# Reordering the start of the MLP up-projection: operand splits on ACT and DVE, weight sums on Pool, and the matching semaphore counts

A Trainium2 kernel in raw Bass, reviewed for correctness before it was run.

## The reference

~~~python
import jax, jax.numpy as jnp
from jax import lax
import numpy as np
D_MODEL = 1024
BATCH = 1
SEQ = 1024
DEPTH = 1
CHUNK = 64
QUERY_BLOCK = 128
FOX_HEAD_DIM = 64
N_FOX_HEADS = (D_MODEL // 2) // FOX_HEAD_DIM
D_FOX = N_FOX_HEADS * FOX_HEAD_DIM
GDN_HEAD_DIM = 128
N_GDN_HEADS = (D_MODEL // 2) // GDN_HEAD_DIM
D_GDN = N_GDN_HEADS * GDN_HEAD_DIM
D_MIX = D_FOX + D_GDN
CONV_K = 4
D_FF = 4 * D_MODEL
EPS = 1e-6
PROJ_SIZES = (D_FOX, D_FOX, D_FOX, N_FOX_HEADS, D_GDN, D_GDN, D_GDN, N_GDN_HEADS, N_GDN_HEADS, D_GDN)
D_PROJ = sum(PROJ_SIZES)
kernel_name = "fox_gdn_hymba_sandwich_block"
def rms_norm(x, w):
    xf = x.astype(jnp.float32)
    y = xf * lax.rsqrt(jnp.mean(xf * xf, axis=-1, keepdims=True) + EPS)
    return (y * w.astype(jnp.float32)).astype(x.dtype)
def causal_depthwise_conv(x, w):
    k, c = w.shape
    return lax.conv_general_dilated(
        x, w[:, None, :].astype(x.dtype), window_strides=(1,), padding=[(k - 1, 0)],
        dimension_numbers=("NWC", "WIO", "NWC"), feature_group_count=c)
def forgetting_attention(q, k, v, log_f):
    b, s, h, d = q.shape
    scale = d ** -0.5
    cum = jnp.cumsum(log_f, axis=1).transpose(0, 2, 1)
    outs = []
    for i in range(s // QUERY_BLOCK):
        qs, qe = i * QUERY_BLOCK, (i + 1) * QUERY_BLOCK
        qb = q[:, qs:qe]
        kb = k[:, :qe]
        vb = v[:, :qe]
        logits = jnp.einsum("bqhd,bkhd->bhqk", qb, kb).astype(jnp.float32) * scale
        logits = logits + cum[:, :, qs:qe, None] - cum[:, :, None, :qe]
        mask = jnp.arange(qe)[None, :] <= (qs + jnp.arange(QUERY_BLOCK))[:, None]
        logits = jnp.where(mask, logits, -jnp.inf)
        p = jax.nn.softmax(logits, axis=-1)
        outs.append(jnp.einsum("bhqk,bkhd->bqhd", p.astype(v.dtype), vb))
    return jnp.concatenate(outs, axis=1)
def gated_delta_chunked(q, k, v, g, beta):
    b, s, h, dk = q.shape
    dv = v.shape[-1]
    n = s // CHUNK
    def to_chunks(t):
        return t.reshape(b, n, CHUNK, h, t.shape[-1]).transpose(0, 3, 1, 2, 4)
    q, k, v = to_chunks(q), to_chunks(k), to_chunks(v)
    g = g.reshape(b, n, CHUNK, h).transpose(0, 3, 1, 2)
    beta = beta.reshape(b, n, CHUNK, h).transpose(0, 3, 1, 2)
    gc = jnp.cumsum(g, axis=-1)
    incl = jnp.tril(jnp.ones((CHUNK, CHUNK), dtype=bool))
    strict = jnp.tril(jnp.ones((CHUNK, CHUNK), dtype=bool), k=-1)
    decay = jnp.exp(jnp.where(incl, gc[..., :, None] - gc[..., None, :], -jnp.inf))
    k_beta = k * beta[..., None]
    v_beta = v * beta[..., None]
    m = jnp.where(strict, jnp.einsum("bhncd,bhnkd->bhnck", k_beta, k) * decay, 0.0)
    eye = jnp.broadcast_to(jnp.eye(CHUNK, dtype=m.dtype), m.shape)
    t_inv = lax.linalg.triangular_solve(eye + m, eye, left_side=True, lower=True,
                                        unit_diagonal=True)
    u = jnp.einsum("bhnck,bhnkv->bhncv", t_inv, v_beta)
    w = jnp.einsum("bhnck,bhnkd->bhncd", t_inv, k_beta * jnp.exp(gc)[..., None])
    a_intra = jnp.einsum("bhncd,bhnkd->bhnck", q, k) * decay
    q_dec = q * jnp.exp(gc)[..., None]
    k_dec = k * jnp.exp(gc[..., -1:] - gc)[..., None]
    g_last = jnp.exp(gc[..., -1])
    def step(state, inp):
        qd, kd, uc, wc, ac, gl = inp
        v_new = uc - jnp.einsum("bhcd,bhdv->bhcv", wc, state)
        o = jnp.einsum("bhcd,bhdv->bhcv", qd, state) + jnp.einsum("bhck,bhkv->bhcv", ac, v_new)
        state = state * gl[..., None, None] + jnp.einsum("bhcd,bhcv->bhdv", kd, v_new)
        return state, o
    def chunk_major(t):
        return jnp.moveaxis(t, 2, 0)
    state0 = jnp.zeros((b, h, dk, dv), dtype=jnp.float32)
    _, o = lax.scan(step, state0, (chunk_major(q_dec), chunk_major(k_dec), chunk_major(u),
                                   chunk_major(w), chunk_major(a_intra), chunk_major(g_last)))
    return o.transpose(1, 0, 3, 2, 4).reshape(b, s, h, dv)
def setup_inputs(seed: int = 0) -> dict:
    key = jax.random.key(seed)
    ks = jax.random.split(key, 16)
    f32 = jnp.float32
    def gain(k, n):
        return 1.0 + 0.1 * jax.random.normal(k, (n,), f32)
    x = jax.random.normal(ks[0], (BATCH, SEQ, D_MODEL), f32)
    pre_mix_norm = gain(ks[1], D_MODEL)
    w_in = jax.random.normal(ks[2], (D_MODEL, D_PROJ), f32) * D_MODEL ** -0.5
    fox_f_bias = 3.0 + 0.5 * jax.random.normal(ks[3], (N_FOX_HEADS,), f32)
    fox_out_norm = gain(ks[4], FOX_HEAD_DIM)
    gdn_conv_w = jax.random.normal(ks[5], (CONV_K, 3 * D_GDN), f32) * CONV_K ** -0.5
    gdn_a_log = jnp.log(jax.random.uniform(ks[6], (N_GDN_HEADS,), f32, 1.0, 16.0))
    dt = jnp.exp(jax.random.uniform(ks[7], (N_GDN_HEADS,), f32, np.log(1e-3), np.log(1e-1)))
    gdn_dt_bias = dt + jnp.log(-jnp.expm1(-dt))
    gdn_out_norm = gain(ks[8], GDN_HEAD_DIM)
    w_out = jax.random.normal(ks[9], (D_MIX, D_MODEL), f32) * D_MIX ** -0.5
    post_mix_norm = gain(ks[10], D_MODEL)
    pre_mlp_norm = gain(ks[11], D_MODEL)
    w_up = jax.random.normal(ks[12], (D_MODEL, D_FF), f32) * D_MODEL ** -0.5
    w_down = jax.random.normal(ks[13], (D_FF, D_MODEL), f32) * D_FF ** -0.5
    post_mlp_norm = gain(ks[14], D_MODEL)
    return {"x": x, "pre_mix_norm": pre_mix_norm, "w_in": w_in, "fox_f_bias": fox_f_bias,
            "fox_out_norm": fox_out_norm, "gdn_conv_w": gdn_conv_w, "gdn_a_log": gdn_a_log,
            "gdn_dt_bias": gdn_dt_bias, "gdn_out_norm": gdn_out_norm, "w_out": w_out,
            "post_mix_norm": post_mix_norm, "pre_mlp_norm": pre_mlp_norm, "w_up": w_up,
            "w_down": w_down, "post_mlp_norm": post_mlp_norm}
def reference(x, pre_mix_norm, w_in, fox_f_bias, fox_out_norm, gdn_conv_w, gdn_a_log,
              gdn_dt_bias, gdn_out_norm, w_out, post_mix_norm, pre_mlp_norm, w_up, w_down,
              post_mlp_norm):
    b, s, _ = x.shape
    split_at = [int(v) for v in np.cumsum(PROJ_SIZES)[:-1]]
    for _layer in range(DEPTH):
        h = rms_norm(x, pre_mix_norm)
        proj = h @ w_in
        fq, fk, fv, ff, gq, gk, gv, gb, ga, gz = jnp.split(proj, split_at, axis=-1)
        fq = fq.reshape(b, s, N_FOX_HEADS, FOX_HEAD_DIM)
        fk = fk.reshape(b, s, N_FOX_HEADS, FOX_HEAD_DIM)
        fv = fv.reshape(b, s, N_FOX_HEADS, FOX_HEAD_DIM)
        log_f = jax.nn.log_sigmoid(ff.astype(jnp.float32) + fox_f_bias.astype(jnp.float32))
        fox_o = forgetting_attention(fq, fk, fv, log_f)
        fox_o = rms_norm(fox_o, fox_out_norm).reshape(b, s, D_FOX)
        qkv = jax.nn.silu(causal_depthwise_conv(jnp.concatenate([gq, gk, gv], axis=-1), gdn_conv_w))
        qkv = qkv.astype(jnp.float32)
        cq, ck, cv = jnp.split(qkv, [D_GDN, 2 * D_GDN], axis=-1)
        cq = cq.reshape(b, s, N_GDN_HEADS, GDN_HEAD_DIM)
        ck = ck.reshape(b, s, N_GDN_HEADS, GDN_HEAD_DIM)
        cv = cv.reshape(b, s, N_GDN_HEADS, GDN_HEAD_DIM)
        cq = cq * lax.rsqrt(jnp.sum(cq * cq, axis=-1, keepdims=True) + EPS) * GDN_HEAD_DIM ** -0.5
        ck = ck * lax.rsqrt(jnp.sum(ck * ck, axis=-1, keepdims=True) + EPS)
        beta = jax.nn.sigmoid(gb.astype(jnp.float32))
        g = -jnp.exp(gdn_a_log.astype(jnp.float32)) * jax.nn.softplus(
            ga.astype(jnp.float32) + gdn_dt_bias.astype(jnp.float32))
        gdn_o = gated_delta_chunked(cq, ck, cv, g, beta)
        gate = jax.nn.silu(gz.astype(jnp.float32)).reshape(b, s, N_GDN_HEADS, GDN_HEAD_DIM)
        gdn_o = (rms_norm(gdn_o, gdn_out_norm) * gate).astype(x.dtype).reshape(b, s, D_GDN)
        mixed = jnp.concatenate([fox_o, gdn_o], axis=-1) @ w_out
        x = x + rms_norm(mixed, post_mix_norm)
        h = rms_norm(x, pre_mlp_norm)
        y = jnp.square(jax.nn.relu(h @ w_up)) @ w_down
        x = x + rms_norm(y, post_mlp_norm)
    return x
_drawn_inputs = setup_inputs
def setup_inputs(seed=0):
    import zlib
    import numpy as np
    out = dict(_drawn_inputs(seed))
    spreads = {}
    factors = {}
    for name, (base, spread) in spreads.items():
        noise = np.random.default_rng([zlib.crc32(name.encode()), seed]).standard_normal(out[name].shape)
        drawn = base * np.exp(spread * noise) if base else spread * noise
        out[name] = __import__('jax').numpy.asarray(drawn.astype(out[name].dtype))
    for name, factor in factors.items():
        out[name] = (out[name] * factor).astype(out[name].dtype)
    return out
~~~

## The kernel before

This version passed the check below.

Parts that the change does not touch are left out, as marked.

~~~python
from contextlib import ExitStack
import itertools
import concourse.bass as bass
from concourse import mybir
F32 = mybir.dt.float32
F32R = mybir.dt.float32r
BF16 = mybir.dt.bfloat16
ALU = mybir.AluOpType
ACT = mybir.ActivationFunctionType
AX_X = mybir.AxisListType.X
P = 128
SEQ = 1024
D = 1024
KT = D // P
NT = SEQ // P
HALF = SEQ // 2
D_FF = 4 * D
FT = D_FF // P
CHUNK = 128
NCHUNK = SEQ // CHUNK
FOX_HEADS, FOX_DIM = 8, 64
GDN_HEADS, GDN_DIM = 4, 128
D_GDN = GDN_HEADS * GDN_DIM
D_FOX = FOX_HEADS * FOX_DIM
TAPS = 4
EPS = 1e-6
LEVELS = 7
LOWEST = -3.0e38
FQ, FK, FV, FF = 0, D_FOX, 2 * D_FOX, 3 * D_FOX
GQ = FF + FOX_HEADS
GK, GV = GQ + D_GDN, GQ + 2 * D_GDN
GB = GQ + 3 * D_GDN
GA = GB + GDN_HEADS
GZ = GA + GDN_HEADS
BLOCKS = (FV, GZ, GQ, GK, GV, FQ, FK)
NB = len(BLOCKS)
CONV_BLOCKS = (2, 3, 4)
CQ, CK, CV, CZ = range(4)
COL = {"FQ": FQ, "FK": FK, "FV": FV, "GQ": GQ, "GK": GK, "GV": GV, "GZ": GZ}
KIND_ROW = {"GQ": 0, "GK": 1, "GV": 2, "GZ": 3, "FV": 4, "FQ": 5, "FK": 6}
PAIR_KINDS = [("FV", 0), ("GZ", 0), ("GQ", 0), ("FQ", 0), ("GK", 0), ("FK", 0), ("GV", 0),
              ("FV", 2), ("GQ", 2), ("GZ", 2), ("GK", 2), ("FQ", 2), ("GV", 2), ("FK", 2)]
NPAIR = len(PAIR_KINDS)
CONV_KIND = {"GQ": 0, "GK": 1, "GV": 2}
def pair_is_conv(f):
    return PAIR_KINDS[f][0] in CONV_KIND
CONV_PAIRS = [f for f in range(NPAIR) if pair_is_conv(f)]
PAIR_OF = {(kind, h + side): f for f, (kind, h) in enumerate(PAIR_KINDS) for side in range(2)}
ROW_CUM, ROW_BETA, ROW_G, ROW_REST = 0, 32, 64, 96
BETA, MINUS_G, G_EXP, G_REST = range(4)
HT = NT // 2
IDENT, DECAY_MASK, LEVEL_MASK = 0, 1, 2
N_CONST = 2 + LEVELS
def numbered(names):
    return {name: n + 1 for n, name in enumerate(names)}
HEAD_PREP = [
# ... lines 57 to 68 left out
NFILL_BANKS = 3
ACT_READS = ("fv", "z", "knT", "qnT", "qdT", "kbT", "X", "W")
DVE_READS = ("k", "q", "v", "N", "A", "M0", "TX", "XR", "U")
FOX_TILES = [(h, hh, qb) for h in range(GDN_HEADS) for hh in range(2) for qb in range(NT)]
NFT = len(FOX_TILES)
FOX_CHUNKS = [(i, c) for i, (_, _, qb) in enumerate(FOX_TILES) for c in range(qb // 4 + 1)]
FOX_CHUNK = {c: n for n, c in enumerate(FOX_CHUNKS)}
NFC = len(FOX_CHUNKS)
def last_chunk(i):
    return FOX_CHUNK[(i, FOX_TILES[i][2] // 4)]
PHASE, LAST_PHASE, FOX_START = 90.0, 34.0, 8.0
PLAN = {"pe": [], "act": [], "dve": [], "pool": [], "sp": []}
# ... lines 81 to 140 left out
def plan_fox():
    total, share = sum(fox_weight(i) for i in range(NFT)), 0.87
    starts, done = [], 0.0
    for i in range(NFT + 2):
        part = done / total
        starts.append(FOX_START + part / share * (GDN_HEADS * PHASE - FOX_START) if part < share
                      else GDN_HEADS * PHASE + (part - share) / (1 - share) * LAST_PHASE)
        done += fox_weight(i) if i < NFT else 2.5
    at("act", 0.0, "k_hi", 0)
# ... lines 150 to 188 left out
ORDER = {engine: [item for _, item in sorted(items, key=lambda x: x[0])] for engine, items in PLAN.items()}
def numbered_of(engine, *kinds):
    return numbered([item for item in ORDER[engine] if item[0] in kinds])
FILLS = [item[1] for item in ORDER["pe"] if item[0] == "fill"]
FILL = numbered(FILLS)
ACT_PREP = numbered_of("act", "square", "read", "gl", "decay")
DVE_PREP = numbered_of("dve", "mean", "scale", "kb", "read")
POOL_PREP = numbered_of("pool", "power", "decay", "kd", "kbg", "qd", "level", "R0")
TAILS = [item[1] for item in ORDER["pool"] if item[0] == "tail_power"]
TAIL = numbered(TAILS)
MEAN = numbered([item[1] for item in ORDER["dve"] if item[0] == "tail_mean"])
NORM_SUM = numbered_of("dve", "mean")
FOX_RR = numbered([tail for tail in MEAN if tail[0] == "fox"])
NORMS = [item[1:] for item in ORDER["dve"] if item[0] == "tail_norm"]
NORM = numbered(NORMS)
def norms_of(t):
    return max(count for (_, (_, tile)), count in NORM.items() if tile == t)
IN_PRE = 2
IN_BEFORE = [(0, 1), (1, 1), (0, 2), (1, 2)]
def in_turns(f):
    return (6, 7, 5, 4, 3) if f < IN_PRE else (1, 6, 7, 5, 2, 4, 3)
IN_SPLIT_ORDER, IN_UP_ORDER = list(IN_BEFORE), list(IN_BEFORE)
# ... lines 211 to 213 left out
IN_UP, IN_SPLIT = numbered(IN_UP_ORDER), numbered(IN_SPLIT_ORDER)
# ... lines 215 to 222 left out
def in_splits_after(f, i):
# ... lines 224 to 226 left out
    for g in range(f + 1):
        for j in in_turns(g):
            count = max(count, target)
            target = IN_SPLIT[(g + 1, j)] if (g + 1, j) not in IN_BEFORE else 0
            if (g, j) == (f, i):
                return IN_SPLIT_ORDER[count:max(count, target)]
IN_C_ORDER = ("u2", "u3", "c22", "c21", "c12")
def in_c(f, what):
    return 5 * f + IN_C_ORDER.index(what) + 1
CONV_OPS = [(side, n, tap) for side in range(2) for n in range(2) for tap in range(1, TAPS)]
CONV_SHARE = ((0, 2), (2, 4), (4, 6), (6, 8), (8, 10), (10, 11), (11, 12))
# ... lines 238 to 245 left out
def build(nc, x, pre_mix_norm, w_in, fox_f_bias, fox_out_norm, gdn_conv_w, gdn_a_log,
# ... lines 247 to 253 left out
    with ExitStack() as ctx:
        def sem(name):
            return ctx.enter_context(nc.semaphore(name))
        ps = ctx.enter_context(nc.psum_tensor("ps", [P, 8 * 512], F32))
# ... lines 258 to 261 left out
        HK = KT // 2
        FP = FT // 2
# ... lines 264 to 298 left out
        I_BT_AT = {6: 147392, 7: 163776, 5: 180160, 4: 196544, 3: 212928}
# ... lines 300 to 304 left out
        I_RING_AT = {"A": 36992, "B": 41088, "X": 32896, 6: 123136, 7: 127232, 5: 77952, 4: 86144, 3: 90240}
# ... lines 306 to 311 left out
        HALO = TAPS - 1
# ... lines 313 to 319 left out
        SET_AT = (45184, 69760)
# ... lines 321 to 338 left out
        SMALL = 143232
# ... lines 340 to 482 left out
        PARAM_LOADS = 9
        I_S_ORDER = (5, 6, 7, 3)
        I_BT = numbered([(5, 0), (3, 0), (5, 1), (3, 1), (6, 0), (7, 0), (6, 1), (7, 1), (4, 2)])
        BT_PARTS = (slice(0, 3 * P), slice(3 * P, 4 * P), slice(0, 4 * P))
        POST_ORDER = []
        for _f in range(NPAIR):
            if _f >= 1 and not pair_is_conv(_f - 1) and PAIR_KINDS[_f - 1][0] in ("GZ", "FQ"):
                POST_ORDER.append((_f - 1, 0))
            if _f >= 2 and pair_is_conv(_f - 2):
                POST_ORDER.append((_f - 2, 1))
            if _f >= 1 and not pair_is_conv(_f - 1) and PAIR_KINDS[_f - 1][0] in ("GZ", "FQ"):
                POST_ORDER.append((_f - 1, 1))
            if _f >= 1 and pair_is_conv(_f - 1):
                POST_ORDER.append((_f - 1, 0))
        POST_ORDER.append((NPAIR - 2, 1))
        POST = numbered(POST_ORDER)
# ... lines 499 to 528 left out
        proj_dram = nc.dram_tensor("proj_dram", (GDN_HEADS, len(KIND_ROW), P, SEQ), F32, kind="Internal").ap()
        act_dram = nc.dram_tensor("act_dram", (8, FP, P, HALF), F32, kind="Internal").ap()
        xn_dram = nc.dram_tensor("xn_dram", (SEQ, D), F32, kind="Internal").ap()
# ... lines 532 to 550 left out
        BT_AT = {6: 147392, 7: 163776, 5: 180160, 4: 196544, 3: 212928}
# ... lines 552 to 556 left out
        RING_AT = {"A": 36992, "B": 41088, "X": 32896, 6: 123008, 7: 131200, 5: 77952, 4: 86144, 3: 90240}
# ... lines 558 to 569 left out
        D_AT = (28800, 36992, 127104, 77952, 86144, 94336, 102528)
# ... lines 571 to 591 left out
        y_done = sem("y_done")
        x_new_ready = sem("x_new_ready")
        h2_normed = sem("h2_normed")
        h2_turned = sem("h2_turned")
# ... lines 596 to 598 left out
        t1_ready = sem("t1_ready")
        t24_ready = sem("t24_ready")
        bt_hi_ready = sem("bt_hi_ready")
        bt_lo_ready = sem("bt_lo_ready")
        s_ready = sem("s_ready")
        u_hi_ready = sem("u_hi_ready")
# ... lines 605 to 628 left out
        NPRE = 3
        BEFORE = [(0, 1), (1, 1), (0, 2), (1, 2), (2, 1), (2, 2)]
        UP_ORDER = list(BEFORE)
        SPLIT_ORDER = list(BEFORE)
# ... lines 633 to 637 left out
        UP, SPLIT = numbered(UP_ORDER), numbered(SPLIT_ORDER)
# ... lines 639 to 642 left out
        RING_BEFORE = {}
# ... lines 644 to 647 left out
        def splits_after(f, i):
# ... lines 649 to 651 left out
            for g in range(f + 1):
                for j in up_turns(g):
                    count = max(count, target)
                    target = SPLIT[(g + 1, j)] if (g + 1, j) not in BEFORE else 0
                    if (g, j) == (f, i):
                        return SPLIT_ORDER[count:max(count, target)]
        S_ORDER = (5, 6, 7, 3)
        def s_count(f, i):
            return 4 * f + S_ORDER.index(i) + 1
        def top_count(f, first=False):
            if f % 2 == 0 and not (first and f == 2):
                return f // 2 + 1
            return {1: 1, 2: 2}[f] if first else (f - 1) // 2 + 3
        def top_slot(f, first=False):
            return 1 if first and f == 2 else f % 2
        C_ORDER = ("u2", "u3", "c22", "c22r", "c21", "c21r", "c12", "c12r")
        def c_count(f, what):
            return 8 * f + C_ORDER.index(what) + 1
        def c_bank(f, which):
            return banks(4 * (f % 2) + "abcd".index(which))
        BT_ORDER = [(i, part) for part in range(2) for i in (6, 7, 5, 4, 3)]
        BT = numbered(BT_ORDER)
        BT_COLS = (slice(0, 3 * P), slice(3 * P, 4 * P))
        def up_weights(f, i):
            first = (f, i) in BEFORE
            top, bot = w_top[top_slot(f, first)], w_bot[f % 2]
            if i == 1:
                return top[:, 0:HK, :]
            if i == 2:
                return top[:, HK:KT, :]
            if i == 4:
                return bot[:, HK:KT, :]
            return s_w[:, S_ORDER.index(i), :, :]
        def wait_up_weights(eng, f, i):
            if i in (1, 2):
                first = (f, i) in BEFORE
                eng.wait_ge(top_loaded[top_slot(f, first)], 16 * (NPAIR // 2 + top_count(f, first)))
            elif i == 4:
                eng.wait_ge(bot_loaded[f % 2], 16 * (NPAIR // 2 + f // 2 + 1))
            else:
                eng.wait_ge(s_ready, s_count(f, i))
        PASSES = (1, 2, 6, 7, 5, 4, 3)
        SET_OF = (0, 0, 1, 0, 1, 0, 1)
        NSTEP = len(PASSES) * FP
        LAST = 4
        NSLOT = 3
        WD_GROUPS = [((0, 0), a, b) for a, b in ((0, 1), (1, 2), (2, 4), (4, 8), (8, 12), (12, 16))]
        WD_GROUPS += [(q, a, a + 4) for a in range(0, FP, 4) for q in ((1, 0), (1, 1), (0, 1))]
        WD_FIRST = 3
# ... lines 701 to 707 left out
        PACE = {7: (8, 2), 6: (9, 2), 4: (8 + 2 * FP, 1), 5: (9 + 3 * FP, 1)}
# ... lines 709 to 725 left out
        def _(sp):
# ... lines 727 to 828 left out
            for f in range(NPAIR):
# ... lines 830 to 839 left out
                if f >= 2 and pair_is_conv(f - 2):
                    store_pair(f - 2)
                if f >= 1 and not pair_is_conv(f - 1):
                    store_pair(f - 1)
                if f == 2:
# ... lines 845 to 883 left out
            def store_x_new(t):
                sp.wait_ge(x_new_ready, t + 1)
                sp.dma_start(xn_dram[t * P:(t + 1) * P, :], x_t[t % 2][:, :]).then_inc(xn_stored[t % 2], 16)
            def load_top(f, first=False):
# ... lines 888 to 992 left out
        def _(act):
# ... lines 994 to 1003 left out
            def i_hi(f, i):
                n, r = (f, i), in_ring_of(f, i)
                wait_i_weights(act, f, i)
                if IN_RING_BEFORE[n] is not None:
                    act.wait_ge(i_done, IN_UP[IN_RING_BEFORE[n]])
                elif r == 7:
# ... lines 1010 to 1014 left out
                nc.scalar.activation(i_ring_hi[r][:, :, :], i_weights(f, i), ACT.Copy).then_inc(i_hi_ready, 1)
            def bt_hi_part(i, part):
                cols = BT_PARTS[part]
                tiles = HT if part else HT - 1
                if i in (6, 4):
                    act.wait_ge(x_t24, 2 * tiles)
                elif i == 5:
                    act.wait_ge(x_t1, tiles)
                elif i == 7:
                    act.wait_ge(x_lo, HT + tiles)
                else:
                    act.wait_ge(x_raw, HT + tiles)
                if i == 7 and part == 0:
                    act.wait_ge(gate_w_lo_ready, 1)
                if i == 3 and part == 0:
                    act.wait_ge(x_normed, NT)
                nc.scalar.activation(i_bt_hi[i][:, :, cols], i_bt_raw[i][:, :, cols], ACT.Copy).then_inc(x_bt_hi, 1)
            def p1_out(f):
                after(act, f, 1)
                if f >= 3:
# ... lines 1035 to 1039 left out
            def side_free(f):
# ... lines 1041 to 1045 left out
                else:
                    act.wait_ge(proj_stored[f % 2], stores_of(f - 2))
            def c11_out(f):
                after(act, f, 2)
                side_free(f)
# ... lines 1051 to 1078 left out
            for t in range(NT):
# ... lines 1080 to 1092 left out
                if t == 6:
                    i_hi(0, 2)
                    p1_out(0)
            x_out(NT - 2)
            i_hi(1, 2)
            p1_out(1)
            bt_hi_part(5, 0)
            bt_hi_part(3, 0)
            x_out(NT - 1)
            bt_hi_part(5, 1)
            bt_hi_part(3, 1)
            for part in range(2):
                for i in (6, 7):
                    bt_hi_part(i, part)
            i_hi(0, 6)
            i_hi(0, 7)
            c11_out(0)
            c11_out(1)
            act.wait_ge(params_loaded, 16 * PARAM_LOADS)
            act.wait_ge(x_bt_lo, I_BT[(7, 1)])
# ... lines 1113 to 1116 left out
            i_hi(0, 5)
            bt_hi_part(4, 2)
            i_hi(0, 4)
            i_hi(0, 3)
# ... lines 1121 to 1248 left out
            for f in range(NPAIR):
                for n, i in enumerate(in_turns(f)):
                    if i == 1:
                        p1_out(f)
                    elif i == 2:
                        c11_out(f)
                    for g, j in in_splits_after(f, i):
                        i_hi(g, j)
# ... lines 1257 to 1289 left out
            def x_new_square(t):
                act.wait_ge(x_new_ready, t + 1)
                nc.scalar.activation(y_buf[t % 2][:, :], x_t[t % 2][:, :], ACT.Square, accum_out=o_ss[:, NT + t:NT + t + 1]).then_inc(o_square, 1)
            def h2_out(t):
                act.wait_ge(h2_turned, t + 1)
                if t < HT:
# ... lines 1296 to 1298 left out
                    nc.scalar.activation(h_raw[:, :, cols], turned, ACT.Copy).then_inc(h2_raw_ready, 1)
                else:
                    cols = slice((t - HT) * P, (t - HT + 1) * P)
                    nc.scalar.activation(h_b22[:, :, cols], banks(7).rearrange("p (k m) -> p k m", k=HK), ACT.Copy).then_inc(h2_raw_ready, 1)
            def up_hi(f, i):
                n, r = (f, i), ring_of(f, i)
                wait_up_weights(act, f, i)
                if RING_BEFORE[n] is not None:
                    act.wait_ge(up_done, UP[RING_BEFORE[n]])
                elif r == "A":
                    act.wait_ge(out_done, NT - 1)
                elif r in ("X", "B"):
                    act.wait_ge(out_done, NT)
                elif r == 6:
                    act.wait_ge(xn_stored[1], 16 * HT)
                    act.wait_ge(h2_normed, NT)
                elif r == 7:
                    act.wait_ge(h2_turned, NT)
                elif r == 5:
                    act.wait_ge(bt_lo_ready, BT[(6, 1)])
                else:
                    act.wait_ge(bt_lo_ready, BT[(4, 1)])
                nc.scalar.activation(ring_hi[r][:, :, :], up_weights(f, i), ACT.Copy).then_inc(u_hi_ready, 1)
            def bt_hi_part(i, part):
                cols = BT_COLS[part]
                tiles = HT - 1 + part
                if i in (6, 4):
                    act.wait_ge(t24_ready, 2 * tiles)
                elif i == 5:
                    act.wait_ge(t1_ready, tiles)
                elif i == 7:
                    act.wait_ge(h2_lo_ready, HT + tiles)
                else:
                    act.wait_ge(h2_raw_ready, HT + tiles)
                if i != 6:
                    act.wait_ge(out_done, NT)
                nc.scalar.activation(bt_hi[i][:, :, cols], bt_raw[i][:, :, cols], ACT.Copy).then_inc(bt_hi_ready, 1)
            def first_bank(f):
                return banks((0, 4, 5)[f]) if f < NPRE else c_bank(f, "a")
            def p1_out(f):
                act.wait_ge(up_done, UP[(f, 1)])
                if f >= 3:
                    act.wait_ge(c_step, c_count(f - 3, "u2"))
                elif f == 2:
                    act.wait_ge(xn_stored[0], 16 * HT)
                    act.wait_ge(h2_normed, NT - 1)
                nc.scalar.activation(p1_buf[f % 3][:, :], first_bank(f), ACT.Copy).then_inc(p1_copied, 1)
            def c11_out(f):
                act.wait_ge(up_done, UP[(f, 2)])
                if f >= 3:
# ... lines 1349 to 1355 left out
                act.wait_ge(c11_relu, f + 1)
                nc.scalar.activation(c11[f % 3][:, :], c11[f % 3][:, :], ACT.Square).then_inc(c11_ready, 1)
            m_hi_part(0)
            for t in range(NT - 1):
                m_hi_part(t + 1)
                out_square(t)
                if t >= 1:
                    h2_out(t - 1)
                x_new_square(t)
            up_hi(0, 1)
            out_square(NT - 1)
            up_hi(1, 1)
            h2_out(NT - 2)
            up_hi(0, 2)
            p1_out(0)
            x_new_square(NT - 1)
            up_hi(1, 2)
            bt_hi_part(6, 0)
            p1_out(1)
            bt_hi_part(7, 0)
            bt_hi_part(5, 0)
            c11_out(0)
            up_hi(2, 1)
            up_hi(2, 2)
            bt_hi_part(4, 0)
            h2_out(NT - 1)
            bt_hi_part(3, 0)
            c11_out(1)
            p1_out(2)
            for i in (6, 7, 5, 4, 3):
                bt_hi_part(i, 1)
            up_hi(0, 6)
            up_hi(0, 7)
            c11_out(2)
            up_hi(0, 5)
            up_hi(0, 4)
            up_hi(0, 3)
            for f in range(FP):
                for i in up_turns(f):
                    if i == 1:
                        p1_out(f)
                    elif i == 2:
                        c11_out(f)
                    for g, j in splits_after(f, i):
                        up_hi(g, j)
            def d_hi(n):
                s = d_slot(n)
                act.wait_ge(raw_loaded[n % 4], 16 * (GDN_HEADS + n // 4 + 1))
                if n == 0:
                    act.wait_ge(u_lo_ready, SPLIT[(FP - 1, 4)])
                    act.wait_ge(s_ready, 4 * FP)
                elif n == 1:
                    act.wait_ge(up_done, UP[(FP - 1, 2)])
                elif n == 2:
                    act.wait_ge(up_done, UP[(FP - 1, 7)])
                    act.wait_ge(act_stored[0], 112 * FP // 2)
# ... lines 1412 to 1479 left out
        def _(dve):
# ... lines 1481 to 1493 left out
            def i_lo(f, i):
                r = in_ring_of(f, i)
                dve.wait_ge(i_hi_ready, IN_SPLIT[(f, i)])
                nc.vector.tensor_tensor(i_ring_lo[r][:, :, :], i_weights(f, i), i_ring_hi[r][:, :, :].bitcast(F32), ALU.subtract).then_inc(i_lo_ready, 1)
            def bt_lo_part(i, part):
                cols = BT_PARTS[part]
                dve.wait_ge(x_bt_hi, I_BT[(i, part)])
                if i == 4:
                    dve.wait_ge(gate_done, 2)
# ... lines 1503 to 1524 left out
            nc.vector.tensor_tensor(gate_w_lo[:, :, :], gate_w[:, :, :], gate_w_hi[:, :, :].bitcast(F32), ALU.subtract).then_inc(gate_w_lo_ready, 1)
            bt_lo_part(5, 0)
            bt_lo_part(3, 0)
            x_out(NT - 1)
            bt_lo_part(5, 1)
            bt_lo_part(3, 1)
            for part in range(2):
                for i in (6, 7):
                    bt_lo_part(i, part)
            i_lo(0, 6)
            i_lo(0, 7)
# ... lines 1536 to 1540 left out
            i_lo(0, 5)
            bt_lo_part(4, 2)
            i_lo(0, 4)
            i_lo(0, 3)
# ... lines 1545 to 1569 left out
            def gates_out(half):
# ... lines 1571 to 1573 left out
                nc.vector.tensor_scalar(gates_all[:, MINUS_G, :, cols], turned_gates(ROW_G), -1.0, None, ALU.mult).then_inc(gates_copied, 1)
            def c_out(f, i):
                after(dve, f, i)
                if i == 6:
# ... lines 1578 to 1739 left out
            for f in range(NPAIR):
                for n, i in enumerate(in_turns(f)):
                    if i > 2:
                        c_out(f, i)
                    for g, j in in_splits_after(f, i):
                        i_lo(g, j)
# ... lines 1746 to 1786 left out
                if t == 0:
                    dve.wait_ge(late_loaded, 32)
                dve.wait_ge(o_power, 2 * t + 1)
                nc.vector.scalar_tensor_tensor(out=y_buf[t % 2][:, :], in0=out_banks(t), scalar=o_rs[:, t:t + 1], in1=post_mix_row[:, :],
                                               op0=ALU.mult, op1=ALU.mult).then_inc(y_done, 1)
            def x_new_add(t):
                dve.wait_ge(row_loaded[t % 2], 16 * (GDN_HEADS + t // 2 + 1))
                dve.wait_ge(y_done, t + 1)
                nc.vector.tensor_tensor(x_t[t % 2][:, :], x_t[t % 2][:, :], y_buf[t % 2][:, :], ALU.add).then_inc(x_new_ready, 1)
            def h2_norm(t):
                dve.wait_ge(o_power, 2 * t + 2)
                nc.vector.scalar_tensor_tensor(out=y_buf[t % 2][:, :], in0=x_t[t % 2][:, :], scalar=o_rs[:, NT + t:NT + t + 1], in1=pre_mlp_row[:, :],
                                               op0=ALU.mult, op1=ALU.mult).then_inc(h2_normed, 1)
            def up_lo(f, i):
                r = ring_of(f, i)
                dve.wait_ge(u_hi_ready, SPLIT[(f, i)])
                nc.vector.tensor_tensor(ring_lo[r][:, :, :], up_weights(f, i), ring_hi[r][:, :, :].bitcast(F32), ALU.subtract).then_inc(u_lo_ready, 1)
            def bt_lo_part(i, part):
                cols = BT_COLS[part]
                dve.wait_ge(bt_hi_ready, BT[(i, part)])
                nc.vector.tensor_tensor(bt_lo[i][:, :, cols], bt_raw[i][:, :, cols], bt_hi[i][:, :, cols].bitcast(F32), ALU.subtract).then_inc(bt_lo_ready, 1)
            m_lo_part(0)
            for t in range(NT - 1):
                m_lo_part(t + 1)
                out_mean(t, 0)
                if 1 <= t <= HT:
                    h2_lo_part(t - 1)
                elif t > HT:
                    t1_part(t - 1)
                out_norm(t)
                if t > HT:
                    t3_part(t - 1)
                x_new_add(t)
                out_mean(t, 1)
                h2_norm(t)
            up_lo(0, 1)
            t1_part(NT - 2)
            out_mean(NT - 1, 0)
            up_lo(1, 1)
            out_norm(NT - 1)
            x_new_add(NT - 1)
            t3_part(NT - 2)
            up_lo(0, 2)
            out_mean(NT - 1, 1)
            up_lo(1, 2)
            h2_norm(NT - 1)
            bt_lo_part(6, 0)
            bt_lo_part(7, 0)
            up_lo(2, 1)
            up_lo(2, 2)
            bt_lo_part(5, 0)
            t1_part(NT - 1)
            t3_part(NT - 1)
            bt_lo_part(4, 0)
            bt_lo_part(3, 0)
            for i in (6, 7, 5, 4, 3):
                bt_lo_part(i, 1)
                up_lo(0, i)
            def psum_add(f, what, bank, other, dst):
                nc.vector.tensor_tensor(dst, c_bank(f, bank), other, ALU.add).then_inc(c_step, 1)
            def relu_square(f, what, tile):
                dve.wait_ge(c_step, c_count(f, what) - 1)
                nc.vector.scalar_tensor_tensor(out=tile[:, :], in0=tile[:, :], scalar=0.0, in1=tile[:, :], op0=ALU.max, op1=ALU.mult).then_inc(c_step, 1)
            def c_out(f, i):
                dve.wait_ge(up_done, UP[(f, i)])
                if i == 6:
                    dve.wait_ge(p1_copied, f + 1)
                    psum_add(f, "u2", "b", p1_buf[f % 3][:, :], u2_buf[:, :])
                elif i == 7:
                    dve.wait_ge(c_step, c_count(f, "u2"))
                    psum_add(f, "u3", "c", u2_buf[:, :], u3_buf[:, :])
                elif i == 5:
                    if f >= 2:
                        dve.wait_ge(act_sums, 4 * (f - 2) + 4)
                        dve.wait_ge(act_stored[f % 2], 112 * (f // 2))
                    dve.wait_ge(c_step, c_count(f, "u3"))
                    psum_add(f, "c22", "d", u3_buf[:, :], c22[f % 2][:, :])
                    relu_square(f, "c22r", c22[f % 2])
                elif i == 4:
                    psum_add(f, "c21", "c", u2_buf[:, :], c21[f % 2][:, :])
                    relu_square(f, "c21r", c21[f % 2])
                elif i == 3:
                    psum_add(f, "c12", "d", u2_buf[:, :], c12[f % 2][:, :])
                    relu_square(f, "c12r", c12[f % 2])
            def d_lo(n):
                s = d_slot(n)
                dve.wait_ge(d_hi_ready, 2 * n + 1)
                nc.vector.tensor_tensor(da_lo[s][:, :], a_raw[n % 4][:, :], da_hi[s][:, :].bitcast(F32), ALU.subtract).then_inc(d_lo_ready, 1)
                dve.wait_ge(d_hi_ready, 2 * n + 2)
                nc.vector.tensor_tensor(db_lo[s][:, :], d_moving(n), db_hi[s][:, :].bitcast(F32), ALU.subtract).then_inc(d_lo_ready, 1)
            for f in range(FP):
                for i in up_turns(f):
                    if (f, i) == (FP - 1, 3):
                        d_lo(0)
                    if i > 2:
                        c_out(f, i)
                    for g, j in splits_after(f, i):
                        up_lo(g, j)
            def c22_block(m):
                dve.wait_ge(d_done, 5 * FP)
                dve.wait_ge(evac_act, E_BACK + m + 1)
                nc.vector.tensor_tensor(c_bot[:, m, HALF:D], banks(4 + m), c_bot[:, m, 0:HALF], ALU.add).then_inc(evac_dve, 1)
            def c21_block(m):
                dve.wait_ge(d_done, 6 * FP)
                nc.vector.tensor_tensor(c_bot[:, m, 0:HALF], banks(m), c_bot[:, m, 0:HALF], ALU.add).then_inc(evac_dve, 1)
            def bottom_mean(m):
                n = 2 * NT + m
                dve.wait_ge(o_square, n + 1)
                nc.vector.tensor_scalar(o_ms[:, n:n + 1], o_ss[:, n:n + 1], 1.0 / D, EPS, ALU.mult, ALU.add).then_inc(o_mean, 1)
            def bottom_finish(m):
                n = 2 * NT + m
                y = c_bot[:, m, :]
                if m == 0:
                    dve.wait_ge(late_loaded, 80)
# ... lines 1901 to 1944 left out
        def _(pool):
# ... lines 1946 to 1951 left out
            def x_t24_part(t):
# ... lines 1953 to 1957 left out
                nc.gpsimd.tensor_tensor(i_raw[:, HK:KT, cols], i_raw[:, HK:KT, cols], i_raw[:, 0:HK, cols], ALU.subtract).then_inc(x_t24, 1)
            def s_part(f, i):
                top, bot = i_top[f % 2], i_bot[f % 2]
                a11, a12, a21, a22 = top[:, 0:HK, :], top[:, HK:KT, :], bot[:, 0:HK, :], bot[:, HK:KT, :]
# ... lines 1962 to 1983 left out
            x_t24_part(NT - 2)
            s_part(0, 5)
            s_part(0, 6)
            x_t24_part(NT - 1)
            s_part(0, 7)
            s_part(0, 3)
            for i in I_S_ORDER:
                s_part(1, i)
            pool.wait_ge(x_bt_lo, I_BT[(7, 1)])
            for s in range(2):
# ... lines 1994 to 1996 left out
            for f in range(2, NPAIR):
                for i in I_S_ORDER:
                    s_part(f, i)
            def level(p, g, lev):
                mask = const[:, LEVEL_MASK + lev, :] if lev < LEVELS - 1 else last_level[:, :]
# ... lines 2002 to 2094 left out
            def t24_part(t):
                cols = slice((t - HT) * P, (t - HT + 1) * P)
                pool.wait_ge(t1_ready, t - HT + 1)
                pool.wait_ge(h2_raw_ready, t + 1)
                nc.gpsimd.tensor_tensor(h_raw[:, 0:HK, cols], h_b22[:, :, cols], h_t1[:, :, cols], ALU.subtract).then_inc(t24_ready, 1)
                pool.wait_ge(t24_ready, 2 * (t - HT) + 1)
                nc.gpsimd.tensor_tensor(h_raw[:, HK:KT, cols], h_raw[:, HK:KT, cols], h_raw[:, 0:HK, cols], ALU.subtract).then_inc(t24_ready, 1)
            def s_part(f, i):
                top, bot = w_top[f % 2], w_bot[f % 2]
                a11, a12, a21, a22 = top[:, 0:HK, :], top[:, HK:KT, :], bot[:, 0:HK, :], bot[:, HK:KT, :]
# ... lines 2105 to 2116 left out
                else:
                    pool.wait_ge(s_ready, s_count(f, 6))
                    nc.gpsimd.tensor_tensor(dst, a12, s_w[:, 1, :, :], ALU.subtract).then_inc(s_ready, 1)
            def act_sum_part(f):
                a11, a12, a21, a22 = c11[f % 3][:, :], c21[f % 2][:, :], c12[f % 2][:, :], c22[f % 2][:, :]
                pool.wait_ge(c11_ready, f + 1)
                pool.wait_ge(c_step, c_count(f, "c12r"))
                if f >= 1:
                    pool.wait_ge(act_stored[(f - 1) % 2], 112 * ((f - 1) // 2 + 1))
                nc.gpsimd.tensor_tensor(s_act[7][:, :], a11, a21, ALU.subtract).then_inc(act_sums, 1)
                nc.gpsimd.tensor_tensor(s_act[5][:, :], a21, a22, ALU.add).then_inc(act_sums, 1)
                pool.wait_ge(act_sums, 4 * f + 2)
                nc.gpsimd.tensor_tensor(s_act[6][:, :], s_act[5][:, :], a11, ALU.subtract).then_inc(act_sums, 1)
                pool.wait_ge(act_sums, 4 * f + 3)
                nc.gpsimd.tensor_tensor(s_act[3][:, :], a12, s_act[6][:, :], ALU.subtract).then_inc(act_sums, 1)
            for t in range(NT):
                power(2 * t)
                if t > HT:
                    t24_part(t - 1)
                power(2 * t + 1)
            pool.wait_ge(h2_normed, NT)
            for i in (5, 6):
                s_part(0, i)
            t24_part(NT - 1)
            for i in (7, 3):
                s_part(0, i)
            for i in S_ORDER:
                s_part(1, i)
            for f in range(FP):
                if f + 2 < FP:
                    for i in S_ORDER:
                        s_part(f + 2, i)
                act_sum_part(f)
            def t_part(i, kf):
                b11, b12, b21, b22 = (wd[q][:, kf, :] for q in ((0, 0), (0, 1), (1, 0), (1, 1)))
                if i in PACE:
                    pool.wait_ge(d_lo_ready, 2 * (PACE[i][0] + PACE[i][1] * kf))
                if i == 7:
                    wd_wait(pool, (1, 1), kf)
                    wd_wait(pool, (0, 1), kf)
                    nc.gpsimd.tensor_tensor(b12, b22, b12, ALU.subtract).then_inc(t_ready, 1)
                elif i == 6:
                    pool.wait_ge(t_ready, t_count(7, kf))
                    pool.wait_ge(d_lo_ready, 2 * kf + 2)
                    nc.gpsimd.tensor_tensor(b11, b12, b11, ALU.add).then_inc(t_ready, 1)
# ... lines 2162 to 2178 left out
        def _(pe):
# ... lines 2180 to 2470 left out
            def up(f, i):
# ... lines 2472 to 2475 left out
                if i == 1:
                    b_hi, b_lo = ba_hi[:, 0:HK, :], ba_lo[:, 0:HK, :]
                elif i == 2:
                    b_hi, b_lo = ba_hi[:, HK:KT, :], ba_lo[:, HK:KT, :]
                else:
                    b_hi, b_lo = bt_hi[i][:, :, :], bt_lo[i][:, :, :]
                pe.wait_ge(u_lo_ready, SPLIT[(f, i)])
                if (f, i) == (0, 1):
                    pe.wait_ge(h2_lo_ready, HT)
                    pe.wait_ge(y_done, NT - 1)
                elif (f, i) in ((1, 1), (2, 1)):
                    pe.wait_ge(m_lo_ready, NT)
                elif i == 2:
                    pe.wait_ge(p1_copied, f + 1)
                elif i == 4:
                    pe.wait_ge(c_step, c_count(f, "u3"))
                elif i == 3:
                    pe.wait_ge(c_step, c_count(f, "c22"))
                elif f == 0:
                    pe.wait_ge(bt_lo_ready, BT[(i, 1)])
                    pe.wait_ge(y_done, NT)
                elif f == 1:
                    if i == 6:
                        pe.wait_ge(c11_relu, NPRE)
                        pe.wait_ge(h2_lo_ready, NT)
                elif i == 1:
                    pe.wait_ge(c11_relu, f - 1)
                elif i == 6:
                    pe.wait_ge(c_step, c_count(f - 2, "u2"))
                elif i == 7:
                    pe.wait_ge(c_step, c_count(f - 2, "c21"))
                else:
                    pe.wait_ge(c_step, c_count(f - 2, "c12"))
                if f == 0 and i in (4, 3):
                    pe.wait_ge(bt_lo_ready, BT[(i, 1)])
                for k in range(HK):
                    nc.tensor.matmul(acc, ring_hi[r][:, k, :], b_hi[:, k, :], start=(first and k == 0), stop=False, skip_group_check=True)
                    nc.tensor.matmul(acc, ring_hi[r][:, k, :], b_lo[:, k, :], start=False, stop=False, skip_group_check=True)
                    last = nc.tensor.matmul(acc, ring_lo[r][:, k, :], b_hi[:, k, :], start=False, stop=(k == HK - 1), skip_group_check=True)
                last.then_inc(up_done, 1)
            for n, (f, i) in enumerate(UP_ORDER):
                if n == 4:
                    turn_h2(NT - 1)
                up(f, i)
            def d_product(n, m, start, stop):
                s, acc = d_slot(n), d_bank(n // FP, m)
                cols = slice(m * P, (m + 1) * P)
                nc.tensor.matmul(acc, da_hi[s][:, cols], db_hi[s][:, :], start=start, stop=False, skip_group_check=True)
                nc.tensor.matmul(acc, da_hi[s][:, cols], db_lo[s][:, :], start=False, stop=False, skip_group_check=True)
                return nc.tensor.matmul(acc, da_lo[s][:, cols], db_hi[s][:, :], start=False, stop=stop, skip_group_check=True)
            def banks_ready(p, m):
                if p == 0 and m == 0:
                    pe.wait_ge(c_step, c_count(FP - 2, "c12"))
                    pe.wait_ge(c11_relu, FP - 1)
# ... lines 2530 to 2557 left out
_INS = ['x', 'pre_mix_norm', 'w_in', 'fox_f_bias', 'fox_out_norm', 'gdn_conv_w', 'gdn_a_log', 'gdn_dt_bias', 'gdn_out_norm',
        'w_out', 'post_mix_norm', 'pre_mlp_norm', 'w_up', 'w_down', 'post_mlp_norm']
_OUTS = [((1, SEQ, D), 'float32')]
def shape_constants():
    import numpy as np
    row, col = np.arange(P)[:, None], np.arange(P)[None, :]
    tiles = np.zeros((N_CONST + 1, P, P), np.float32)
    tiles[IDENT] = row == col
    same_chunk = row // CHUNK == col // CHUNK
    tiles[DECAY_MASK] = np.where(same_chunk & (col >= row), 0.0, -1e30)
    tiles[N_CONST] = np.where(col <= row, 0.0, -1e30)
    for lev in range(LEVELS):
        size = 2 ** lev
        tiles[LEVEL_MASK + lev] = (row // (2 * size) == col // (2 * size)) & (col // size % 2 == 1) & (row // size % 2 == 0)
    keep = np.ones((P, SEQ), np.float32)
    keep[ROW_G:ROW_G + 32, ::CHUNK] = 0.0
    return np.ascontiguousarray(tiles.transpose(1, 0, 2).reshape(P, (N_CONST + 1) * P)), keep
def kernel(**inputs):
    import numpy as _np
# ... lines 2577 to 2583 left out
    for name, a in given.items():
        arrays[f"in_{name}_dram"] = a
        args.append(nc.dram_tensor(f"in_{name}_dram", a.shape, _mybir.dt.from_np(a.dtype), kind="ExternalInput").ap())
    for i, (shape, dtype) in enumerate(_OUTS):
        dt = _mybir.dt.from_np(_np.dtype(dtype))
        args.append(nc.dram_tensor(f"out_{i}_dram", shape, dt, kind="ExternalOutput").ap())
    args.append(nc.dram_tensor("mixed", (SEQ, P + D), F32, kind="Internal").ap())
    args.append(nc.dram_tensor("gate_dram", (FOX_HEADS + GDN_HEADS, SEQ), F32, kind="Internal").ap())
# ... lines 2592 to 2596 left out
~~~

## The change

The change shortens the hand-over from the output projection to the Winograd up-projection. ACT and DVE now interleave the splits of the transformed activations with the weight splits in the order PE consumes them, so each product can start once its own operand is ready. ACT's and DVE's split orders now differ, so the shared table `BT` becomes `BT_HI` and `BT_LO`. Pool starts the first weight sums earlier, operand 6 waits only for the half of `t24_part` that produces it, and DVE takes the first two PSUM sums between splits.

~~~diff
--- before.py
+++ after.py
@@ -668,10 +668,10 @@
         def c_count(f, what):
             return 8 * f + C_ORDER.index(what) + 1
         def c_bank(f, which):
             return banks(4 * (f % 2) + "abcd".index(which))
-        BT_ORDER = [(i, part) for part in range(2) for i in (6, 7, 5, 4, 3)]
-        BT = numbered(BT_ORDER)
+        BT_HI = numbered([(6, 0), (7, 0), (5, 0), (6, 1), (7, 1), (4, 0), (5, 1), (3, 0), (4, 1), (3, 1)])
+        BT_LO = numbered([(i, part) for i in (6, 7, 5, 4, 3) for part in range(2)])
         BT_COLS = (slice(0, 3 * P), slice(3 * P, 4 * P))
         def up_weights(f, i):
             first = (f, i) in BEFORE
             top, bot = w_top[top_slot(f, first)], w_bot[f % 2]
@@ -1314,17 +1314,17 @@
                     act.wait_ge(h2_normed, NT)
                 elif r == 7:
                     act.wait_ge(h2_turned, NT)
                 elif r == 5:
-                    act.wait_ge(bt_lo_ready, BT[(6, 1)])
-                else:
-                    act.wait_ge(bt_lo_ready, BT[(4, 1)])
+                    act.wait_ge(bt_lo_ready, BT_LO[(6, 1)])
+                else:
+                    act.wait_ge(bt_lo_ready, BT_LO[(4, 1)])
                 nc.scalar.activation(ring_hi[r][:, :, :], up_weights(f, i), ACT.Copy).then_inc(u_hi_ready, 1)
             def bt_hi_part(i, part):
                 cols = BT_COLS[part]
                 tiles = HT - 1 + part
                 if i in (6, 4):
-                    act.wait_ge(t24_ready, 2 * tiles)
+                    act.wait_ge(t24_ready, 2 * tiles - (1 if i == 6 else 0))
                 elif i == 5:
                     act.wait_ge(t1_ready, tiles)
                 elif i == 7:
                     act.wait_ge(h2_lo_ready, HT + tiles)
@@ -1371,25 +1371,28 @@
             x_new_square(NT - 1)
             up_hi(1, 2)
             bt_hi_part(6, 0)
             p1_out(1)
+            up_hi(2, 1)
             bt_hi_part(7, 0)
+            up_hi(2, 2)
+            c11_out(0)
+            h2_out(NT - 1)
+            up_hi(0, 6)
             bt_hi_part(5, 0)
-            c11_out(0)
-            up_hi(2, 1)
-            up_hi(2, 2)
+            p1_out(2)
+            bt_hi_part(6, 1)
+            bt_hi_part(7, 1)
+            up_hi(0, 7)
+            c11_out(1)
             bt_hi_part(4, 0)
-            h2_out(NT - 1)
+            bt_hi_part(5, 1)
+            up_hi(0, 5)
             bt_hi_part(3, 0)
-            c11_out(1)
-            p1_out(2)
-            for i in (6, 7, 5, 4, 3):
-                bt_hi_part(i, 1)
-            up_hi(0, 6)
-            up_hi(0, 7)
             c11_out(2)
-            up_hi(0, 5)
+            bt_hi_part(4, 1)
             up_hi(0, 4)
+            bt_hi_part(3, 1)
             up_hi(0, 3)
             for f in range(FP):
                 for i in up_turns(f):
                     if i == 1:
@@ -1802,9 +1805,9 @@
                 dve.wait_ge(u_hi_ready, SPLIT[(f, i)])
                 nc.vector.tensor_tensor(ring_lo[r][:, :, :], up_weights(f, i), ring_hi[r][:, :, :].bitcast(F32), ALU.subtract).then_inc(u_lo_ready, 1)
             def bt_lo_part(i, part):
                 cols = BT_COLS[part]
-                dve.wait_ge(bt_hi_ready, BT[(i, part)])
+                dve.wait_ge(bt_hi_ready, BT_HI[(i, part)])
                 nc.vector.tensor_tensor(bt_lo[i][:, :, cols], bt_raw[i][:, :, cols], bt_hi[i][:, :, cols].bitcast(F32), ALU.subtract).then_inc(bt_lo_ready, 1)
             m_lo_part(0)
             for t in range(NT - 1):
                 m_lo_part(t + 1)
@@ -1822,27 +1825,22 @@
             up_lo(0, 1)
             t1_part(NT - 2)
             out_mean(NT - 1, 0)
             up_lo(1, 1)
+            up_lo(0, 2)
             out_norm(NT - 1)
             x_new_add(NT - 1)
             t3_part(NT - 2)
-            up_lo(0, 2)
             out_mean(NT - 1, 1)
             up_lo(1, 2)
             h2_norm(NT - 1)
             bt_lo_part(6, 0)
-            bt_lo_part(7, 0)
             up_lo(2, 1)
             up_lo(2, 2)
-            bt_lo_part(5, 0)
             t1_part(NT - 1)
             t3_part(NT - 1)
-            bt_lo_part(4, 0)
-            bt_lo_part(3, 0)
-            for i in (6, 7, 5, 4, 3):
-                bt_lo_part(i, 1)
-                up_lo(0, i)
+            up_lo(0, 6)
+            bt_lo_part(6, 1)
             def psum_add(f, what, bank, other, dst):
                 nc.vector.tensor_tensor(dst, c_bank(f, bank), other, ALU.add).then_inc(c_step, 1)
             def relu_square(f, what, tile):
                 dve.wait_ge(c_step, c_count(f, what) - 1)
@@ -1867,8 +1865,14 @@
                     relu_square(f, "c21r", c21[f % 2])
                 elif i == 3:
                     psum_add(f, "c12", "d", u2_buf[:, :], c12[f % 2][:, :])
                     relu_square(f, "c12r", c12[f % 2])
+            for i in (7, 5, 4, 3):
+                bt_lo_part(i, 0)
+                bt_lo_part(i, 1)
+                up_lo(0, i)
+                if i in (5, 4):
+                    c_out(0, 6 if i == 5 else 7)
             def d_lo(n):
                 s = d_slot(n)
                 dve.wait_ge(d_hi_ready, 2 * n + 1)
                 nc.vector.tensor_tensor(da_lo[s][:, :], a_raw[n % 4][:, :], da_hi[s][:, :].bitcast(F32), ALU.subtract).then_inc(d_lo_ready, 1)
@@ -1877,9 +1881,9 @@
             for f in range(FP):
                 for i in up_turns(f):
                     if (f, i) == (FP - 1, 3):
                         d_lo(0)
-                    if i > 2:
+                    if i > 2 and (f, i) not in ((0, 6), (0, 7)):
                         c_out(f, i)
                     for g, j in splits_after(f, i):
                         up_lo(g, j)
             def c22_block(m):
@@ -2132,15 +2136,17 @@
             for t in range(NT):
                 power(2 * t)
                 if t > HT:
                     t24_part(t - 1)
+                if t == NT - 1:
+                    pool.wait_ge(x_new_ready, NT)
+                    s_part(0, 5)
                 power(2 * t + 1)
+            s_part(0, 6)
             pool.wait_ge(h2_normed, NT)
-            for i in (5, 6):
-                s_part(0, i)
+            s_part(0, 7)
             t24_part(NT - 1)
-            for i in (7, 3):
-                s_part(0, i)
+            s_part(0, 3)
             for i in S_ORDER:
                 s_part(1, i)
             for f in range(FP):
                 if f + 2 < FP:
@@ -2491,9 +2497,9 @@
                     pe.wait_ge(c_step, c_count(f, "u3"))
                 elif i == 3:
                     pe.wait_ge(c_step, c_count(f, "c22"))
                 elif f == 0:
-                    pe.wait_ge(bt_lo_ready, BT[(i, 1)])
+                    pe.wait_ge(bt_lo_ready, BT_LO[(i, 1)])
                     pe.wait_ge(y_done, NT)
                 elif f == 1:
                     if i == 6:
                         pe.wait_ge(c11_relu, NPRE)
@@ -2506,9 +2512,9 @@
                     pe.wait_ge(c_step, c_count(f - 2, "c21"))
                 else:
                     pe.wait_ge(c_step, c_count(f - 2, "c12"))
                 if f == 0 and i in (4, 3):
-                    pe.wait_ge(bt_lo_ready, BT[(i, 1)])
+                    pe.wait_ge(bt_lo_ready, BT_LO[(i, 1)])
                 for k in range(HK):
                     nc.tensor.matmul(acc, ring_hi[r][:, k, :], b_hi[:, k, :], start=(first and k == 0), stop=False, skip_group_check=True)
                     nc.tensor.matmul(acc, ring_hi[r][:, k, :], b_lo[:, k, :], start=False, stop=False, skip_group_check=True)
                     last = nc.tensor.matmul(acc, ring_lo[r][:, k, :], b_hi[:, k, :], start=False, stop=(k == HK - 1), skip_group_check=True)
~~~

## The check

The check is the build for the chip, then a run in the instruction-level simulator with its race detector on. The run must end, and the outputs must be finite and agree with the reference within bounds. The ways it can end:

A. it passes
B. a data race: two accesses to the same memory (SBUF, PSUM or DRAM) that nothing orders, a PSUM bank conflict among them
C. a semaphore race: a wait that different increments can meet, or an increment or clear that is not ordered with a wait and can change what the wait sees
D. deadlock or hang: instructions wait on each other for ever, whether the build finds the cycle, the simulator stops, or the run times out
E. NaN or inf turns up in an output or on the way
F. wrong values: finite, but they differ from the reference by more than the check allows
G. a read of memory that was never written or still holds another tile's data, or an access out of bounds
H. the build refuses the kernel: no space, an operand or instruction that the hardware rules do not allow, or a check of the builder such as low-precision accumulation
I. the chip stops the program with an error

## The review, before the run

**Split counters.** ACT issues `bt_hi_part` as (6,0) (7,0) (5,0) (6,1) (7,1) (4,0) (5,1) (3,0) (4,1) (3,1), which is `BT_HI` exactly. DVE issues (6,0) (6,1), then both parts of 7, 5, 4 and 3, which is `BT_LO`. PE waits `bt_lo_ready` at 2, 4, 6, 8 and 10 for products 6, 7, 5, 4 and 3. These counts are right.

**Weight splits.** Both engines keep (0,1) (1,1) (0,2) (1,2) (2,1) (2,2), then (0,6) (0,7) (0,5) (0,4) (0,3). `SPLIT` still holds.

**c_step.** `c_out(0, 6)` and `c_out(0, 7)` move ahead of the main loop, which skips them. u2 is still 1 and u3 still 2. PE's up(0,6) and up(0,7) need from DVE only splits and a `y_done` count that it issues earlier, so there is no cycle. The address of `u2_buf` is not shown; it is now written before the operand-3 splits.

**Pool.** `s_part(0, 5)` waits `x_new_ready` 8, which needs only o_power 15, that is `power(14)`. `power(15)` follows it, so there is no visible cycle unless the hidden weight load waits on `h2_normed`. `s_part(0, 5)` and `s_part(0, 6)` now precede the wait on `h2_normed`. That fits `s_w` lying over the two norm rows, though its address is hidden.

**Rings 6 and 7.** `up_hi` still waits for `xn_stored[1]` and `h2_normed`, or for `h2_turned`. Safe.

**Operand 6 itself.** `t24_part` increments twice per tile. The first operation writes `h_raw[:, 0:HK, cols]` (T2). The second writes `h_raw[:, HK:KT, cols]` (T4). The new wait `2 * tiles - (1 if i == 6 else 0)` gives 5 for three tiles and 7 for four. T2 is complete at 7, so the value ACT reads is correct.

**Reuse of operand 6's raw buffer (least trust).** The second `t24_part` operation also reads T2: `h_raw[:, HK:KT, cols], h_raw[:, HK:KT, cols], h_raw[:, 0:HK, cols], ALU.subtract`. Ring 5 starts at 77952 and rings 4 and 3 at 86144 and 90240. The 8192-byte gap is one half of `h_raw` (4 × 512 × 4 bytes). The ring waits, on operand 6 for ring 5 and on operand 4 for rings 4 and 3, place `h_raw` at 77952. `ring_hi[5]` is 2048 bytes and covers k = 0 of T2 in all 512 columns. `ring_lo[5]` covers k = 1.

`up_hi(0, 5)` is guarded by `act.wait_ge(bt_lo_ready, BT_LO[(6, 1)])`. Formerly that carried t24_ready ≥ 8 through `bt_hi_part(6, 1)`, so the last T4 operation had finished reading T2. Now it carries only 7. The search for another path gives:
- `bt_hi_part(4, 0)` waits t24_ready 6.
- `bt_hi_part(4, 1)`, which waits 8, comes after `up_hi(0, 5)` on ACT.
- `up_hi(0, 7)` waits s_ready 3, but Pool now runs `s_part(0, 7)` before `t24_part(NT - 1)`. Only `s_part(0, 3)` follows it.
- `up_hi(0, 5)` itself waits s_ready 1.
- `bt_hi_part(5, 1)` waits t1_ready, and `bt_hi_part(7, 1)` waits h2_lo_ready. Both come from DVE work that has no visible need of the last T4.
- `p1_out(2)` and `c11_out(1)` wait for PE products that do not use T4.

So nothing visible orders Pool's read of `h_raw[:, 0, 384:512]` before ACT's write of `ring_hi[5]`. DVE's `up_lo(0, 5)` has the same gap at k = 1. Several ACT instructions separate the two in time, so values would probably be right, but a detector that goes by ordering reports it.

**Numerics and shapes.** Unchanged.

Chances: A 0.15, B 0.73, C 0.02, D 0.05, E 0.01, F 0.02, G 0.01, H 0.01, I 0.00.

Forecast: B

## The result

The version failed with a data race.

~~~text
RaceCondition: Single-core race (core 0)
WRITE(ring_hi_5_249) without proper synchronization with prior op READ(h_raw_215) which is Pool instruction #386, but this WRITE is only synchronized with Pool instructions through #385.
Prior Instruction I-8250 :  PL TensorTensor wait:S[t24_ready]>=7 out=[dt.float32@h_raw_215_set+2432:[[4096, 128], [512, 4], [1, 128]]] in=[dt.float32@h_raw_215_set+2432:[[4096, 128], [512, 4], [1, 128]], dt.float32@h_raw_215_set+384:[[4096, 128], [512, 4], [1, 128]]] op=AluOpType.subtract  update:S[t24_ready]++1
Current Instruction I-3034 : ACT Activation wait:S[bt_lo_ready]>=2 out=[dt.float32r@ring_hi_5_249_set:[[512, 128], [1, 512]]] in=[dt.float32@s_w_260_set:[[2048, 128], [1, 512]], 0, 1, 0] func=ActivationFunctionType.Copy  update:S[u_hi_ready]++1
~~~

## The repair

A later version passed the same check. Against the failing version:

~~~diff
--- before.py
+++ after.py
@@ -1309,18 +1309,19 @@
                     act.wait_ge(out_done, NT - 1)
                 elif r in ("X", "B"):
                     act.wait_ge(out_done, NT)
                 elif r == 6:
                     act.wait_ge(xn_stored[1], 16 * HT)
                     act.wait_ge(h2_normed, NT)
                 elif r == 7:
                     act.wait_ge(h2_turned, NT)
                 elif r == 5:
+                    act.wait_ge(t24_ready, 2 * HT)
                     act.wait_ge(bt_lo_ready, BT_LO[(6, 1)])
                 else:
                     act.wait_ge(bt_lo_ready, BT_LO[(4, 1)])
                 nc.scalar.activation(ring_hi[r][:, :, :], up_weights(f, i), ACT.Copy).then_inc(u_hi_ready, 1)
             def bt_hi_part(i, part):
                 cols = BT_COLS[part]
                 tiles = HT - 1 + part
                 if i in (6, 4):
                     act.wait_ge(t24_ready, 2 * tiles - (1 if i == 6 else 0))
@@ -1851,18 +1852,20 @@
                     dve.wait_ge(p1_copied, f + 1)
                     psum_add(f, "u2", "b", p1_buf[f % 3][:, :], u2_buf[:, :])
                 elif i == 7:
                     dve.wait_ge(c_step, c_count(f, "u2"))
                     psum_add(f, "u3", "c", u2_buf[:, :], u3_buf[:, :])
                 elif i == 5:
                     if f >= 2:
                         dve.wait_ge(act_sums, 4 * (f - 2) + 4)
                         dve.wait_ge(act_stored[f % 2], 112 * (f // 2))
+                    else:
+                        dve.wait_ge(bt_lo_ready, BT_LO[(3, 1)])
                     dve.wait_ge(c_step, c_count(f, "u3"))
                     psum_add(f, "c22", "d", u3_buf[:, :], c22[f % 2][:, :])
                     relu_square(f, "c22r", c22[f % 2])
                 elif i == 4:
                     psum_add(f, "c21", "c", u2_buf[:, :], c21[f % 2][:, :])
                     relu_square(f, "c21r", c21[f % 2])
                 elif i == 3:
                     psum_add(f, "c12", "d", u2_buf[:, :], c12[f % 2][:, :])
                     relu_square(f, "c12r", c12[f % 2])
~~~

## Which parts matter

Each of these was run through the same check:

- only the part of the repair at lines 1318 to 1318 (from `act.wait_ge(bt_lo_ready, BT_LO[(6, 1)])`) of the failing version: failed with a data race ("RaceCondition: Single-core race (core 0) / WRITE(c22_0_269) without proper synchronization with prior op READ(h_b22_216) which is DVE instruction #1001, but this WRITE is only synchronized with DVE instructions through #1000. / Prior Instruction I-6337 : DVE TensorTensor wait:S[bt_hi_ready]>=8 out=[dt.float32r@bt_lo3_239_set:[[2048, 128], [512, 4], [1, 384]]] in=[dt.float32@h_b22_216_set:[[2048, 128], [512, 4], [1, 384]], dt.float32@bt_hi3_234_set:[[2048, 128], [512, 4], [1, 384]]] op=AluOpType.subtract  update:S[bt_lo_ready]++1")
- only the part of the repair at lines 1860 to 1860 (from `dve.wait_ge(c_step, c_count(f, "u3"))`) of the failing version: failed with a data race, as before

## Why

The change lost two orderings. In both cases the bytes have two names and the count waited on no longer covers the last reader. The check reported the first; the second appeared once the first was repaired.

**First race: `ring_hi[5]` over `h_raw`.** `t24_part` increments `t24_ready` twice per tile. The first operation writes T2 into `h_raw[:, 0:HK, cols]`. The second writes T4 into `h_raw[:, HK:KT, cols]` and reads T2 again. For the last tile these are counts 7 and 8. The prior instruction in the message is that second operation: it waits `t24_ready` >= 7, writes at +2432 (4 × 512 + 384) and reads at +384. It is Pool #386; #385 is the first operation.

The current instruction is the copy of `s_w` slot 0 (operand 5) into `ring_hi[5]`, with `bt_lo_ready` >= 2, which is `BT_LO[(6, 1)]`. That count implies `bt_hi_part(6, 1)` ran, and `2 * tiles - (1 if i == 6 else 0)` now makes that wait 7. So ACT is ordered only after #385. For operand 6's data 7 is right, since T2 is complete; for reuse of T2's bytes it is one short.

Before the change more than one path covered #386. `bt_hi_part(6, 1)` waited 8, and so did `bt_hi_part(4, 1)`, which then also stood before `up_hi(0, 5)` on ACT. Also, `up_hi(0, 7)`, earlier on ACT than `up_hi(0, 5)`, waits for operand 7's weight sum, and Pool then computed `s_part(0, 7)` after `t24_part(NT - 1)`. Pool now computes it before. By the code, keeping any of these paths would have kept the cover (not run).

**Second race: `c22[0]` over `h_b22`.** With only the line-1318 part applied, the message becomes a write of `c22_0` against DVE #1001, which reads `h_b22` with `bt_hi_ready` >= 8. `BT_HI[(3, 0)]` is 8, so #1001 is `bt_lo_part(3, 0)`. The first write of `c22[0]` is in `c_out(0, 5)`. It waits for PE's product 5, whose wait on `bt_lo_ready` is `BT_LO[(5, 1)]` = 6, and for `c_step` >= 2, raised by u3 in `c_out(0, 7)`.

Formerly u3 came after every `bt_lo_part` on DVE, so `c_step` >= 2 also proved the operand-3 splits done. The change issues `c_out(0, 7)` immediately before `bt_lo_part(3, 0)`. That fits "only synchronized with DVE instructions through #1000", with u3 as #1000.

**The repair.** `act.wait_ge(t24_ready, 2 * HT)` makes ACT wait for 8, after Pool's last read. DVE's write of `ring_lo[5]` follows through `u_hi_ready`. `dve.wait_ge(bt_lo_ready, BT_LO[(3, 1)])` waits for 10, after both operand-3 splits. Both are real orderings, so they cure the races. The second cannot deadlock, because those splits come before it in DVE's own order. Its `else` also applies at f = 1; nothing shown says that trip needs it.

Both parts are needed: line 1318 alone leaves the `c22` race, and line 1860 alone fails as before. Restoring the wait of `2 * tiles` for operand 6 should also close the first race, at the cost of the earlier start (not run).

The split between `BT_HI` and `BT_LO` was left untouched by the passing repair, as was the new order of Pool's sums. The printed code does not give the addresses of `h_raw`, `h_b22` and `c22`; the overlaps rest on the tool's messages.

## On a chip

The first race could do harm: the Trainium skill's "The Big Picture" page says the engines run independently and that unsynchronised access to the same memory is a real hazard, so a late Pool read would take weights for T2 and give a wrong T4. Several ACT instructions lie between, and no run shows whether the timing ever lets it happen. For the second, both accesses of the reported pair are on DVE, with at least two DVE instructions between them; nothing shown measures a write after a read there.

## The review in hindsight

The forecast and the first race were right, down to the pair of instructions. What decided it was asking what `BT_LO[(6, 1)]` had formerly carried ("Now it carries only 7") and then closing off the other paths, including Pool's move of `s_part(0, 7)`.

The second race was missed. The `c_step` paragraph says "u2 is still 1 and u3 still 2" and then looks for a cycle and at `u2_buf`. It did not ask what `dve.wait_ge(c_step, c_count(f, "u3"))` had proved when u3 stood after all the `bt_lo_part` splits. The position was visible: `c_out(0, 7)` now stands before `bt_lo_part(3, 0)`. That `c22[0]` lies over `h_b22` is in no printed line, so the overlap itself could only have been raised as a question, as was done for `u2_buf`.

## What to carry to other kernels

When a wait is lowered because its own reader needs less, follow every later wait that relied on it; one that guards reuse of the buffer may need the old count. When an instruction that raises a semaphore is moved earlier, its count can stay correct while it stops proving that the instructions it used to follow are done. After finding one lost ordering in a reordering, keep looking: here the repair of one exposed another, and both waits were needed.
